# Moving the diagonal-level operands of the GLA intra-chunk product from the vector engine to the scalar engine, with its own semaphore

A Trainium2 kernel in raw Bass, reviewed for correctness before it was run.

## The reference

~~~python
import math
import jax, jax.numpy as jnp
from jax import lax
import numpy as np
D_MODEL = 1024
BATCH = 1
SEQ = 1024
DEPTH = 1
CTX_LEN = 256
GRID_W = 64
CHUNK = 64
NORM_EPS = 1e-6
GDN_HEADS = 4
GDN_DK = 128
GDN_DV = 128
GDN_QKV = 3 * GDN_HEADS * GDN_DK
GLA_HEADS = 4
GLA_DK = 64
GLA_DV = 128
GLA_RANK = 16
GLA_NORMALIZER = 16.0
D_FF = 2816
SPLITS = (GDN_HEADS * GDN_DK, GDN_HEADS * GDN_DK, GDN_HEADS * GDN_DV, GDN_HEADS * GDN_DV,
          2 * GDN_HEADS, 2 * GDN_HEADS,
          GLA_HEADS * GLA_DK, GLA_HEADS * GLA_DK, GLA_HEADS * GLA_DV, GLA_HEADS * GLA_DV, 2 * GLA_RANK)
D_IN_PROJ = sum(SPLITS)
MIX_WIDTH = GDN_HEADS * GDN_DV + GLA_HEADS * GLA_DV
kernel_name = "hybrid_gdn_gla_prefix_dit"
def _rms_norm(x, gain):
    xf = x.astype(jnp.float32)
    y = xf * lax.rsqrt(jnp.mean(xf * xf, axis=-1, keepdims=True) + NORM_EPS)
    return (y * gain).astype(x.dtype)
def _modulate(h, shift, scale):
    return h * (1.0 + scale) + shift
def _heads(t, n_heads):
    b, l, cdim = t.shape
    return t.reshape(b, l, n_heads, cdim // n_heads).transpose(0, 2, 1, 3)
def _merge_heads(t):
    b, h, l, d = t.shape
    return t.transpose(0, 2, 1, 3).reshape(b, l, h * d)
def _l2norm(t):
    return t * lax.rsqrt(jnp.sum(t * t, axis=-1, keepdims=True) + 1e-6)
def _flip(t):
    return jnp.flip(t, axis=2)
def _conv1d_centred(x, w):
    l = x.shape[1]
    xp = jnp.pad(x, ((0, 0), (1, 1), (0, 0)))
    return xp[:, :l] * w[0] + xp[:, 1:l + 1] * w[1] + xp[:, 2:] * w[2]
def _conv_grid_3x3(x, w, b):
    bsz, l, cdim = x.shape
    rows = l // GRID_W
    img = x.reshape(bsz, rows, GRID_W, cdim)
    out = lax.conv_general_dilated(img, w[:, :, None, :], window_strides=(1, 1), padding="SAME",
                                   dimension_numbers=("NHWC", "HWIO", "NHWC"), feature_group_count=cdim)
    return out.reshape(bsz, l, cdim) + b
def _to_chunks(t):
    b, h, l = t.shape[:3]
    t = t.reshape(b, h, l // CHUNK, CHUNK, *t.shape[3:])
    return jnp.moveaxis(t, 2, 0)
def _from_chunks(t):
    t = jnp.moveaxis(t, 0, 2)
    b, h, n, cs, d = t.shape
    return t.reshape(b, h, n * cs, d)
def _gdn_scan(q, k, v, g, beta, s0):
    q, k, v, g, beta = map(_to_chunks, (q, k, v, g, beta))
    dv = v.shape[-1]
    gc = jnp.cumsum(g, axis=-1)
    incl = jnp.tril(jnp.ones((CHUNK, CHUNK), dtype=bool))
    strict = jnp.tril(jnp.ones((CHUNK, CHUNK), dtype=bool), -1)
    diff = gc[..., :, None] - gc[..., None, :]
    decay = jnp.where(incl, jnp.exp(jnp.where(incl, diff, 0.0)), 0.0)
    kb = k * beta[..., None]
    lower = jnp.where(strict, jnp.einsum("nbhcd,nbhsd->nbhcs", kb, k) * decay, 0.0)
    rhs = jnp.concatenate([v * beta[..., None], kb * jnp.exp(gc)[..., None]], axis=-1)
    sol = lax.linalg.triangular_solve(jnp.eye(CHUNK, dtype=lower.dtype) + lower, rhs,
                                      left_side=True, lower=True, unit_diagonal=True)
    u, w = sol[..., :dv], sol[..., dv:]
    attn = jnp.einsum("nbhcd,nbhsd->nbhcs", q, k) * decay
    def step(S, xs):
        q_c, k_c, u_c, w_c, a_c, g_c = xs
        v_new = u_c - jnp.einsum("bhcd,bhde->bhce", w_c, S)
        o = (jnp.einsum("bhcd,bhde->bhce", q_c * jnp.exp(g_c)[..., None], S)
             + jnp.einsum("bhcs,bhse->bhce", a_c, v_new))
        g_last = g_c[..., -1:]
        S = S * jnp.exp(g_last)[..., None] + jnp.einsum(
            "bhcd,bhce->bhde", k_c * jnp.exp(g_last - g_c)[..., None], v_new)
        return S, o
    s_final, o = lax.scan(step, s0, (q, k, u, w, attn, gc))
    return _from_chunks(o), s_final
def _gla_scan(q, k, v, gk, s0):
    q, k, v, gk = map(_to_chunks, (q, k, v, gk))
    gc = jnp.cumsum(gk, axis=-2)
    incl = jnp.tril(jnp.ones((CHUNK, CHUNK), dtype=bool))[:, :, None]
    def step(S, xs):
        q_c, k_c, v_c, g_c = xs
        o_inter = jnp.einsum("bhcd,bhde->bhce", q_c * jnp.exp(g_c), S)
        diff = g_c[..., :, None, :] - g_c[..., None, :, :]
        dec = jnp.where(incl, jnp.exp(jnp.where(incl, diff, 0.0)), 0.0)
        attn = jnp.einsum("bhcd,bhsd,bhcsd->bhcs", q_c, k_c, dec)
        o = o_inter + jnp.einsum("bhcs,bhse->bhce", attn, v_c)
        g_last = g_c[..., -1:, :]
        S = S * jnp.exp(g_last)[..., 0, :, None] + jnp.einsum(
            "bhcd,bhce->bhde", k_c * jnp.exp(g_last - g_c), v_c)
        return S, o
    s_final, o = lax.scan(step, s0, (q, k, v, gc))
    return _from_chunks(o), s_final
def _bidirectional(scan_fn, lat_f, lat_b, ctx_f, ctx_b, s0):
    o_cf, s_cf = scan_fn(*ctx_f, s0)
    o_cb, s_cb = scan_fn(*[_flip(t) for t in ctx_b], s0)
    o_lf, _ = scan_fn(*lat_f, s_cf)
    o_lb, _ = scan_fn(*[_flip(t) for t in lat_b], s_cb)
    return o_lf + _flip(o_lb), o_cf + _flip(o_cb)
def _gdn_prepare(q, k, v, a, b, conv_w, a_log, dt_bias):
    qkv = jax.nn.silu(_conv1d_centred(jnp.concatenate([q, k, v], axis=-1), conv_w))
    q, k, v = jnp.split(qkv, 3, axis=-1)
    q = _l2norm(_heads(q, GDN_HEADS)) * (GDN_DK ** -0.5)
    k = _l2norm(_heads(k, GDN_HEADS))
    v = _heads(v, GDN_HEADS)
    bsz, l = a.shape[:2]
    a = a.reshape(bsz, l, 2, GDN_HEADS)
    g = -jnp.exp(a_log) * jax.nn.softplus(a + dt_bias)
    beta = jax.nn.sigmoid(b.reshape(bsz, l, 2, GDN_HEADS))
    return q, k, v, g.transpose(2, 0, 3, 1), beta.transpose(2, 0, 3, 1)
def _gla_prepare(q, k, v, lr, w_gk, b_gk):
    q = _heads(q, GLA_HEADS) * (GLA_DK ** -0.5)
    k = _heads(k, GLA_HEADS)
    v = _heads(v, GLA_HEADS)
    bsz, l = lr.shape[:2]
    lr = lr.reshape(bsz, l, 2, GLA_RANK)
    gk = jax.nn.log_sigmoid(jnp.einsum("blzr,zrc->zblc", lr, w_gk) + b_gk[:, None, None, :]) / GLA_NORMALIZER
    return q, k, v, _heads(gk[0], GLA_HEADS), _heads(gk[1], GLA_HEADS)
def _hybrid_mixer(h_lat, h_ctx, w_in, gdn_conv, gdn_a_log, gdn_dt_bias, gdn_norm,
                  gla_w_gk, gla_b_gk, gla_norm, w_out, with_ctx_out):
    idx = np.cumsum(SPLITS)[:-1].tolist()
    p_lat = jnp.split((h_lat @ w_in).astype(jnp.float32), idx, axis=-1)
    p_ctx = jnp.split((h_ctx @ w_in).astype(jnp.float32), idx, axis=-1)
    bsz = h_lat.shape[0]
    ql, kl, vl, gl, bl = _gdn_prepare(p_lat[0], p_lat[1], p_lat[2], p_lat[4], p_lat[5], gdn_conv, gdn_a_log, gdn_dt_bias)
    qc, kc, vc, gcx, bc = _gdn_prepare(p_ctx[0], p_ctx[1], p_ctx[2], p_ctx[4], p_ctx[5], gdn_conv, gdn_a_log, gdn_dt_bias)
    s0_a = jnp.zeros((bsz, GDN_HEADS, GDN_DK, GDN_DV), jnp.float32)
    o_a_lat, o_a_ctx = _bidirectional(
        _gdn_scan,
        (ql, kl, vl, gl[0], bl[0]), (ql, kl, vl, gl[1], bl[1]),
        (qc, kc, vc, gcx[0], bc[0]), (qc, kc, vc, gcx[1], bc[1]), s0_a)
    lq, lk, lv, lgf, lgb = _gla_prepare(p_lat[6], p_lat[7], p_lat[8], p_lat[10], gla_w_gk, gla_b_gk)
    cq, ck, cv, cgf, cgb = _gla_prepare(p_ctx[6], p_ctx[7], p_ctx[8], p_ctx[10], gla_w_gk, gla_b_gk)
    s0_b = jnp.zeros((bsz, GLA_HEADS, GLA_DK, GLA_DV), jnp.float32)
    o_b_lat, o_b_ctx = _bidirectional(
        _gla_scan,
        (lq, lk, lv, lgf), (lq, lk, lv, lgb),
        (cq, ck, cv, cgf), (cq, ck, cv, cgb), s0_b)
    def merge(o_a, z, o_b, gate, dtype):
        y_a = _merge_heads(_rms_norm(o_a, gdn_norm)) * jax.nn.silu(z)
        y_b = _merge_heads(_rms_norm(o_b, gla_norm)) * jax.nn.silu(gate)
        return (jnp.concatenate([y_a, y_b], axis=-1).astype(w_out.dtype) @ w_out).astype(dtype)
    y_lat = merge(o_a_lat, p_lat[3], o_b_lat, p_lat[9], h_lat.dtype)
    y_ctx = merge(o_a_ctx, p_ctx[3], o_b_ctx, p_ctx[9], h_ctx.dtype) if with_ctx_out else None
    return y_lat, y_ctx
def _conv_ffn(h, w_up, conv_w, conv_b, w_down, on_grid):
    u = h @ w_up
    u = _conv_grid_3x3(u, conv_w, conv_b) if on_grid else _conv1d_centred(u, conv_w[1]) + conv_b
    a, v = jnp.split(u, 2, axis=-1)
    return (jax.nn.silu(a) * v) @ w_down
def setup_inputs(seed: int = 0) -> dict:
    key = jax.random.key(seed)
    ks = jax.random.split(key, 24)
    n = jax.random.normal
    d = D_MODEL
    dt = jnp.exp(jax.random.uniform(ks[9], (DEPTH, 2, GDN_HEADS), minval=math.log(1e-3), maxval=math.log(0.1)))
    return {
        "x": n(ks[0], (BATCH, SEQ, d), jnp.float32),
        "c": n(ks[1], (BATCH, d), jnp.float32),
        "ctx": n(ks[2], (BATCH, CTX_LEN, d), jnp.float32),
        "c_ctx": n(ks[3], (d,), jnp.float32),
        "w_mod": n(ks[4], (DEPTH, d, 6 * d), jnp.float32) * d ** -0.5,
        "b_mod": n(ks[5], (DEPTH, 6 * d), jnp.float32) * 0.01,
        "norm1": 1.0 + 0.02 * n(ks[6], (DEPTH, d), jnp.float32),
        "w_in": n(ks[7], (DEPTH, d, D_IN_PROJ), jnp.float32) * d ** -0.5,
        "gdn_conv": n(ks[8], (DEPTH, 3, GDN_QKV), jnp.float32) * 3 ** -0.5,
        "gdn_a_log": jnp.log(jax.random.uniform(ks[10], (DEPTH, 2, GDN_HEADS), minval=1.0, maxval=16.0)),
        "gdn_dt_bias": dt + jnp.log(-jnp.expm1(-dt)),
        "gdn_norm": 1.0 + 0.02 * n(ks[11], (DEPTH, GDN_DV), jnp.float32),
        "gla_w_gk": n(ks[12], (DEPTH, 2, GLA_RANK, GLA_HEADS * GLA_DK), jnp.float32) * GLA_RANK ** -0.5,
        "gla_b_gk": 0.1 * n(ks[13], (DEPTH, 2, GLA_HEADS * GLA_DK), jnp.float32),
        "gla_norm": 1.0 + 0.02 * n(ks[14], (DEPTH, GLA_DV), jnp.float32),
        "w_out": n(ks[15], (DEPTH, MIX_WIDTH, d), jnp.float32) * MIX_WIDTH ** -0.5,
        "norm2": 1.0 + 0.02 * n(ks[16], (DEPTH, d), jnp.float32),
        "w_up": n(ks[17], (DEPTH, d, 2 * D_FF), jnp.float32) * d ** -0.5,
        "ffn_conv": n(ks[18], (DEPTH, 3, 3, 2 * D_FF), jnp.float32) / 3.0,
        "ffn_conv_b": 0.01 * n(ks[19], (DEPTH, 2 * D_FF), jnp.float32),
        "w_down": n(ks[20], (DEPTH, D_FF, d), jnp.float32) * D_FF ** -0.5,
        "final_norm": 1.0 + 0.02 * n(ks[21], (d,), jnp.float32),
    }
def reference(x, c, ctx, c_ctx, w_mod, b_mod, norm1, w_in, gdn_conv, gdn_a_log, gdn_dt_bias, gdn_norm,
              gla_w_gk, gla_b_gk, gla_norm, w_out, norm2, w_up, ffn_conv, ffn_conv_b, w_down, final_norm):
    sc_lat = jax.nn.silu(c)[:, None, :]
    sc_ctx = jax.nn.silu(c_ctx)
    for i in range(DEPTH):
        last = i == DEPTH - 1
        m_lat = jnp.split(sc_lat @ w_mod[i] + b_mod[i], 6, axis=-1)
        m_ctx = jnp.split(sc_ctx @ w_mod[i] + b_mod[i], 6, axis=-1)
        h_lat = _modulate(_rms_norm(x, norm1[i]), m_lat[0], m_lat[1])
        h_ctx = _modulate(_rms_norm(ctx, norm1[i]), m_ctx[0], m_ctx[1])
        y_lat, y_ctx = _hybrid_mixer(h_lat, h_ctx, w_in[i], gdn_conv[i], gdn_a_log[i], gdn_dt_bias[i], gdn_norm[i],
                                     gla_w_gk[i], gla_b_gk[i], gla_norm[i], w_out[i], not last)
        x = x + m_lat[2] * y_lat
        h_lat = _modulate(_rms_norm(x, norm2[i]), m_lat[3], m_lat[4])
        x = x + m_lat[5] * _conv_ffn(h_lat, w_up[i], ffn_conv[i], ffn_conv_b[i], w_down[i], True)
        if not last:
            ctx = ctx + m_ctx[2] * y_ctx
            h_ctx = _modulate(_rms_norm(ctx, norm2[i]), m_ctx[3], m_ctx[4])
            ctx = ctx + m_ctx[5] * _conv_ffn(h_ctx, w_up[i], ffn_conv[i], ffn_conv_b[i], w_down[i], False)
    return _rms_norm(x, final_norm)
_drawn_inputs = setup_inputs
def setup_inputs(seed=0):
    import zlib
    import numpy as np
    out = dict(_drawn_inputs(seed))
    spreads = {}
    factors = {'b_mod': 3.04,
     'norm1': 3.637,
     'gdn_norm': 22.363,
     'gla_b_gk': 2.762,
     'gla_norm': 25.128,
     'norm2': 14.099,
     'ffn_conv_b': 31.667,
     'final_norm': 7.215}
    for name, (base, spread) in spreads.items():
        noise = np.random.default_rng([zlib.crc32(name.encode()), seed]).standard_normal(out[name].shape)
        drawn = base * np.exp(spread * noise) if base else spread * noise
        out[name] = __import__('jax').numpy.asarray(drawn.astype(out[name].dtype))
    for name, factor in factors.items():
        out[name] = (out[name] * factor).astype(out[name].dtype)
    return out
~~~

## The kernel before

This version passed the check below.

Parts that the change does not touch are left out, as marked.

~~~python
from contextlib import ExitStack
import concourse.bass as bass
from concourse import mybir
F32 = mybir.dt.float32
F32R = mybir.dt.float32r
U8 = mybir.dt.uint8
BF16 = mybir.dt.bfloat16
ACT = mybir.ActivationFunctionType
ALU = mybir.AluOpType
AX_X = mybir.AxisListType.X
P = 128
D = 1024
KT = D // P
LAT = 1024
CTX = 256
TOK = LAT + CTX
NL = LAT // P
NC = CTX // P
NT = NL + NC
H = 4
HW = H * P
GRID = 64
ROWS = LAT // GRID
FF = 2816
FT = FF // P
EPS = 1e-6
LEVELS = 7
CV = 1 + LAT + 1 + CTX + 1
CO = CV - 2
CTX_AT = LAT + 1
ORDER = (8, 9, 0, 7, 1, 6, 2, 5, 3, 4)
SLOT = [ORDER.index(c) for c in range(NT)]
BATCHES = ((0, 4), (4, 4), (8, 2))
BLK = 32
BPITCH = BLK * P + BLK
SLABS = 2 * NT
# ... lines 37 to 42 left out
RANK = 16
BMOD, NORM1, NORM2, CONV, NGDN, NGLA, BGK, NPV = 0, 48, 56, 64, 100, 101, 102, 106
CTILES = 3 * H
NFC = 10 * 2 * FT // 4
# ... lines 47 to 62 left out
def program(nc, x, c, ctx, c_ctx, w_mod, b_mod, norm1, w_in, gdn_conv, gdn_a_log, gdn_dt_bias, gdn_norm,
            gla_w_gk, gla_b_gk, gla_norm, w_out, norm2, w_up, ffn_conv, ffn_conv_b, w_down, final_norm, out,
            stop=99):
    BASE = 16512
# ... lines 67 to 69 left out
    with es:
        sems = []
        def sem(name):
            sems.append(nc.alloc_semaphore(name))
# ... lines 74 to 78 left out
        PS = es.enter_context(nc.psum_tensor("PS", [P, 8, 512], F32))
# ... lines 80 to 141 left out
        MORD = (1, 2, 0, 3)
# ... lines 143 to 175 left out
        m_dram = nc.dram_tensor("modulation_spill", (P, 8, 512), F32, kind="Internal").ap()
        hhi_dram = nc.dram_tensor("h_high_spill", (P, KT, LAT), F32, kind="Internal").ap()
        hlo_dram = nc.dram_tensor("h_low_spill", (P, KT, LAT), F32, kind="Internal").ap()
        gwhi_dram = nc.dram_tensor("gate_w_high_spill", (2 * H, P, KT, P), F32, kind="Internal").ap()
        gwlo_dram = nc.dram_tensor("gate_w_low_spill", (2 * H, P, KT, P), F32, kind="Internal").ap()
# ... lines 181 to 188 left out
        w_img = nc.dram_tensor("gdn_w_image", (SLABS * 16 * BPITCH,), F32, kind="Internal").ap()
        x_img = nc.dram_tensor("gdn_x_image", (SLABS * 16 * BPITCH,), F32, kind="Internal").ap()
        xt_img = nc.dram_tensor("gdn_xt_image", (SLABS * 16 * BPITCH,), F32, kind="Internal").ap()
# ... lines 192 to 210 left out
        BANK = (0, 2, 5)
        PARTS = (((0, 512), (512, 512)),) + (((0, 512), (512, 512), (1024, 256)),) * 2
# ... lines 213 to 215 left out
        with nc.Block() as block:
# ... lines 217 to 502 left out
            def _(a):
# ... lines 504 to 516 left out
                def root0(t0, t1):
                    a.wait_ge(s_xs, t1)
                    a.activation(rms[:, t0:t1], ssq[:, t0:t1], ACT.Sqrt, scale=1.0 / D, bias=epsc[:, :]).then_inc(s_xr, 1)
                def h_tile(t):
                    u, row = t % 2, t // NL
# ... lines 522 to 539 left out
                def h_high(k):
                    if k:
                        a.wait_ge(s_hs, 32 * k)
                    else:
                        a.wait_ge(s_hta, 2 + NL)
                        a.wait_ge(s_htv, 2 + NL)
                        a.wait_ge(s_qd, 1)
                    a.activation(hsthi[:, :], hT[:, k, 0:LAT], ACT.Copy).then_inc(s_hsh, 1)
                x_stats(3, NL, NT)
                for t in range(NL, NT):
# ... lines 550 to 599 left out
                for b, (t0, w) in enumerate(PARTS[1]):
                    a.wait_ge(s_lm_, b + 1)
                    a.activation(lrab[:, t0:t0 + w], PS[0:48, b, 0:w], ACT.Copy).then_inc(s_le, 1)
            @block.vector
            def _(v):
                v.sem_inc(s_htv, 2)
                v.wait_ge(s_sc, 2)
                for k in range(KT):
                    if k % 4 == 0:
                        v.wait_ge(s_wm[0][k // 4], 16)
                    for w in range(2):
# ... lines 611 to 614 left out
                        else:
                            v.tensor_scalar(mac[:, w, :], wm[0][:, k, :], scol[:, k, w:w + 1], None, ALU.mult).then_inc(s_mac, 1)
                def mod_row(n):
                    v.wait_ge(s_mp, n + 1)
# ... lines 619 to 626 left out
                def normed(n, t0, t1):
# ... lines 628 to 630 left out
                    for t in range(t0, t1):
                        v.tensor_scalar(xt[:, t, :], xt[:, t, :], rstd[:, t:t + 1], None, ALU.mult).then_inc(s_xn, 1)
                def h_tile(t):
                    u, row = t % 2, t // NL
# ... lines 635 to 675 left out
                def conv(kind, h):
                    n = CO if kind else LAT
                    v.wait_ge(s_raw[kind], h + 1)
                    v.tensor_scalar(cv[kind][:, 0:n], raw[kind][:, 1:1 + n], tap(1, kind, h), None, ALU.mult).then_inc(s_cs[kind], 1)
                    for j in (0, 2):
                        v.wait_ge(s_cs[kind], h * 3 + (1 if j == 0 else 2))
# ... lines 682 to 706 left out
                def part(i):
                    for kk in range(4 * (i % 2), 4 * (i % 2) + 4):
# ... lines 709 to 716 left out
                        else:
                            v.tensor_scalar(macc[:, g_, :], w2, scol[:, kk, 0:1], None, ALU.mult).then_inc(s_ma, 1)
                def head(h, last_v):
                    conv(0, h)
# ... lines 721 to 764 left out
        GR = [[place(f"GR{u}{d}", [P, HW], (155.25, 159.25, 79)[u] + 2 * d) for d in range(2)] for u in range(3)]
# ... lines 766 to 775 left out
        v_dram = nc.dram_tensor("v_spill", (NT, P, HW), F32, kind="Internal").ap()
        a_dram = nc.dram_tensor("gdn_a_spill", (NL, 2, P, HW), F32, kind="Internal").ap()
        gc_rows = nc.dram_tensor("gdn_gc_rows", (2, NT, HW), F32, kind="Internal").ap()
        nb_rows = nc.dram_tensor("gdn_beta_rows", (SLABS * HW,), F32, kind="Internal").ap()
# ... lines 780 to 794 left out
        UNITS = []
# ... lines 796 to 802 left out
        UNIT = {u: n for n, u in enumerate(UNITS)}
        WCOL = [GV0 + j * P for j in range(H)] + [GQ0 + j * P for j in range(4)]
        STEPS_S = 2 + 2 * (BLK - 1)
# ... lines 806 to 810 left out
        XT = [[place(f"XT{u}{d}", [P, HW], 15 + 4 * u + 2 * d) for d in range(2)] for u in range(3)]
        X = [[place(f"X{u}{d}", [P, HW], 27 + 4 * u + 2 * d) for d in range(2)] for u in range(2)]
        W = [[place(f"W{u}{d}", [P, HW], 35 + 4 * u + 2 * d) for d in range(2)] for u in range(2)]
        A = [[place(f"A{u}{d}", [P, HW], 43 + 4 * u + 2 * d) for d in range(2)] for u in range(2)]
# ... lines 815 to 817 left out
        S = [place(f"S{d}", [P, HW], 51 + 2 * d) for d in range(2)]
        E = [[place(f"E{u}{d}", [P, HW], 142.25 + 4 * u + 2 * d) for d in range(2)] for u in range(2)]
        V = [[place(f"V{u}{d}", [P, HW], 150.25 + 4 * u + 2 * d) for d in range(2)] for u in range(2)]
# ... lines 821 to 826 left out
        og_dram = nc.dram_tensor("og_spill", (LAT, HW), F32, kind="Internal").ap()
# ... lines 828 to 835 left out
        KC = [[place(f"KC{i}{d}", [P, 2, P], (195, 205)[i] + d) for d in range(2)] for i in range(NC)]
        EC = [[place(f"EC{i}{d}", [P, 2, 1], 175.75 + 0.0625 * i + 0.03125 * d) for d in range(2)] for i in range(NC)]
        s_ca, s_ce = sem("context_k_args"), sem("context_k_factors")
        s_yz, s_hot = sem("y_zeroed"), sem("one_hot_zeroed")
        s_ogs = nc.alloc_semaphore("gdn_out_spilled")
# ... lines 841 to 859 left out
        with nc.Block() as block:
# ... lines 861 to 1183 left out
            def _(a):
# ... lines 1185 to 1213 left out
                def decay(j):
# ... lines 1215 to 1219 left out
                    a.wait_ge(s_za, 3 * j + 1)
                    a.activation(ga[:, :], ga[:, :], ACT.Exp, scale=-1.0).then_inc(s_za, 1)
                    a.wait_ge(s_za, 3 * j + 2)
                    a.activation(ga[:, :], ga[:, :], ACT.Ln, bias=1.0).then_inc(s_za, 1)
# ... lines 1224 to 1234 left out
                a.wait_ge(s_ga, 2)
                a.activation(gtmp[:, 1, :, :], gtmp[:, 1, :, :], ACT.Exp, scale=-1.0).then_inc(s_ga, 1)
                a.wait_ge(s_ga, 3)
                a.activation(gtmp[:, 1, :, :], gtmp[:, 1, :, :], ACT.Ln, bias=1.0).then_inc(s_ga, 1)
# ... lines 1239 to 1274 left out
                def whole(t, d):
                    r = slice(64 * d, 64 * d + 64)
                    a.wait_ge(s_p2[d], t + 1)
                    a.activation(heads(xt_of(t, d)[r, :])[:, :, 64 - 64 * d:128 - 64 * d],
                                 PS[r, 4 * d + 3, 256:512].rearrange("p (h x) -> p h x", h=H), ACT.Copy).then_inc(s_x2[d], 1)
                def decayed(t, d):
                    m = SLOT[chunk_of(d, t)[0]]
# ... lines 1282 to 1284 left out
                    for h in range(H):
                        kd = a.activation(hs(Kd[d], h), PS[:, 4 * d + 2, h * P:(h + 1) * P], ACT.Identity,
                                          scale=gexp[:, 1, d, m * H + h:m * H + h + 1])
                    kd.then_inc(s_kd[d], 1)
                def exps(t, d):
# ... lines 1290 to 1292 left out
                def vcopy(t, d):
                    a.wait_ge(s_vn[d], t + 1)
                    if t > NC:
                        a.wait_ge(s_o[d], t - NC)
                    a.activation(Vn[d][:, :], PS[:, 4 * d + 2, :], ACT.Copy).then_inc(s_vc[d], 1)
                def each(op, t):
                    for d in range(2):
                        op(t, d)
                def context_factors(i):
                    a.wait_ge(s_ca, 2 * i + 2)
                    for d in range(2):
                        at_ = (NL + (i if d == 0 else NC - 1 - i)) * P
                        last = at_ + (P - 1 if d == 0 else 0)
                        a.activation(EC[i][d][:, :, :], gP[:, d, :, last:last + 1], ACT.Exp, scale=1.0 / 16)
                        a.activation(KC[i][d][:, :, :], KC[i][d][:, :, :], ACT.Exp, scale=1.0 / 16).then_inc(s_ce, 1)
                each(exps, 0)
                each(decayed, 0)
# ... lines 1310 to 1320 left out
            def _(g):
# ... lines 1322 to 1380 left out
                def context_keys(i):
                    g.wait_ge(s_ce, 2 * i + 2)
                    for d in range(2):
                        at_ = (NL + (i if d == 0 else NC - 1 - i)) * P
                        g.tensor_tensor(KC[i][d][:, :, :], gk[:, :, at_:at_ + P], KC[i][d][:, :, :], ALU.mult)
                for t in range(NT):
                    for d in range(2):
# ... lines 1388 to 1396 left out
            def _(v):
# ... lines 1398 to 1465 left out
                for b, (m0, n) in enumerate(BATCHES):
                    for d in range(2):
                        o = 8 * m0 + 4 * n * d
                        v.tensor_scalar(nbo[:, o:o + 4 * n].rearrange("p (m h) -> p m h", h=H), beta[:, m0:m0 + n, 4 * d:4 * d + 4],
                                        -1.0, None, ALU.mult).then_inc(s_dt, 1)
                v.tensor_scalar(nbeta[:, :, :], beta[:, :, :], -1.0, None, ALU.mult).then_inc(s_dt, 1)
                v.wait_ge(s_gm, 1)
                v.tensor_copy(gsum[:, :, :, :].rearrange("p a b n -> p (a b n)"), PS[:, 3, 0:160]).then_inc(s_gd, 1)
                v.wait_ge(s_gd, 4)
                v.tensor_scalar(ngc[:, :, :], gsum[:, 0, :, :], -1.0, None, ALU.mult).then_inc(s_dt, 1)
                v.wait_ge(s_rt, 1)
                v.tensor_copy(rows[:, :, :], PS[0:2 * NT * H, 3, 256:512].rearrange("p (a x) -> p a x", a=2)).then_inc(s_rc, 1)
# ... lines 1478 to 1513 left out
                def scaled2(t, d):
                    m = SLOT[chunk_of(d, t)[0]]
                    r = slice(64 - 64 * d, 128 - 64 * d)
                    v.wait_ge(s_y2[d], t + 1)
                    if t:
# ... lines 1519 to 1574 left out
        Ex = [place(f"Ex{i}", [P, 2, 2, P], 94 + 2 * i) for i in range(2)]
        Qbd = [place(f"Qbd{i}", [P, 2, 2, P], 98 + 2 * i) for i in range(2)]
        Kt = [place(f"Kt{i}", [P, 2, P], 102 + i) for i in range(2)]
        AT = place("AT", [P, HW], 104)
        Eq = [place(f"Eq{i}", [P, 2, P], 106 + i) for i in range(2)]
        Qe = [place(f"Qe{i}", [P, 2, P], 108 + i) for i in range(2)]
        Ek = [place(f"Ek{i}", [P, 2, P], 110 + i) for i in range(2)]
        Kde = [place(f"Kde{i}", [P, 2, P], 112 + i) for i in range(2)]
        Kdt = [place(f"Kdt{i}", [P, 2, P], 114 + i) for i in range(2)]
        Sbd = [place(f"Sbd{i}", [P, 2, 2, P], 116 + 2 * i) for i in range(2)]
        hLhi = place("hLhi", [P, KT, 512], 15, F32R)
        hLlo = place("hLlo", [P, KT, 512], 31, F32R)
        HG = ((0, 2), (2, 4), (4, KT))
        s_hr = [[sem(f"h_again_in{r}{i}") for i in range(3)] for r in range(2)]
        s_gu = sem("gate_chunks_used")
        WORD = (0, 1, 4, 5, 2, 6, 3, 7)
        s_w4 = [sem(f"gate_weights_in{i}") for i in range(2)]
        s_m4, s_c4, s_sz = sem("gate_half_product"), sem("gate_half_copied"), [sem(f"gates_silu{i}") for i in range(2)]
        s_qz = sem("level_q_zeroed")
        s_tkg, s_tk5, s_tk6 = sem("gla_pool_tick"), sem("residual_tick"), sem("gated_product_tick")
        s_lq, s_lk, s_lx = sem("level_q_args"), sem("level_k_args"), sem("level_factors")
        s_lQ, s_lK, s_lp, s_lm = sem("level_q"), sem("level_k"), sem("level_product"), sem("level_merged")
        s_de, s_da, s_dk = two("gla_q_factor"), two("gla_k_arg"), two("gla_k_factor")
        s_qe2, s_kde, s_t2, s_kd2 = two("gla_q"), two("gla_k"), two("gla_k_turned"), two("gla_k_copied")
        s_o2, s_u2, s_s2 = two("gla_o"), two("gla_u"), two("gla_state")
        s_og2, s_wo = sem("o_of_backward_added"), [sem(f"w_out_in{k}") for k in range(KT)]
        TORD = (3, 4, 2, 1, 0, 5, 6, 7)
        wo = place("wo", [P, KT, D], 15)
        ogb = [place(f"ogb{i}", [P, HW], 47 + 2 * i) for i in range(2)]
        ogf = [place(f"ogf{i}", [P, HW], (120, 205)[i]) for i in range(2)]
        s_ogb = [sem(f"gdn_out_again_in{i}") for i in range(2)]
        ND = LEVELS + 1
        def og_of(t):
            return ogf[t] if t < 2 else ogb[t % 2]
        def cols(d, i, lat):
# ... lines 1610 to 1614 left out
        x1_dram = nc.dram_tensor("x1_spill", (LAT, D), F32, kind="Internal").ap()
# ... lines 1616 to 1637 left out
        W_AT = (175, 15)
# ... lines 1639 to 1647 left out
        mrow_dram = nc.dram_tensor("modulation_row", (4 * D,), F32, kind="Internal").ap()
# ... lines 1649 to 1663 left out
        HALF = LAT // 2
        TT = HALF // P
# ... lines 1666 to 1668 left out
        RAW_AT, HI_W_AT = (175, 187, 151, 163), (179, 143, 155, 167)
        HI_A_AT, LO_A_AT = (183, 147, 159, 171), (185, 149, 161, 173)
# ... lines 1671 to 1699 left out
        TAPS = [j for j in range(9) if j != 4]
# ... lines 1701 to 1706 left out
        with nc.Block() as block:
            @block.sync
            def _(sp):
# ... lines 1710 to 1724 left out
                        for i in range(3):
                            if i < 2:
                                sp.wait_ge(s_gu, i + 1)
                            else:
                                sp.wait_ge(s_m4, 8)
                            h_again(1, i)
                    if u == 3:
                        sp.wait_ge(s_ogs, 16 * NL)
                        for d in range(2):
                            sp.wait_ge(s_t2[d], NC)
                        for p in range(2):
                            t = TORD[p]
                            sp.dma_start(ogf[p][:, :], og_dram[t * P:(t + 1) * P, :]).then_inc(s_ogb[p], 16)
                for n, k in enumerate(WORD):
                    if n == 4:
                        sp.wait_ge(s_lQ, NL * ND)
                        sp.wait_ge(s_lK, NL * LEVELS + 1)
                        sp.wait_ge(s_qe2[1], NL)
                        sp.dma_start(bm8[:, :], b_mod[0].rearrange("(j n) -> j n", n=512)[4:12, :]).then_inc(s_bm, 16)
                        for i in range(4):
                            sp.dma_start(mg[i][:, :, :], m_dram[:, 2 * i:2 * i + 2, :]).then_inc(s_mg[i], 16)
                    if n == 0:
                        sp.wait_ge(s_gu, 3)
                    if n == 4:
                        sp.wait_ge(s_gu, 4)
                    if n == 6:
                        sp.wait_ge(s_m4, 4 * H)
                    sp.dma_start(wo[:, k, :], w_out[0][k * P:(k + 1) * P, :]).then_inc(s_wo[k], 16)
                def og_row(t):
                    sp.wait_ge(s_5y, t - 1)
                    sp.dma_start(ogb[t % 2][:, :], og_dram[TORD[t] * P:(TORD[t] + 1) * P, :]).then_inc(s_ogb[t % 2], 16)
# ... lines 1756 to 1818 left out
            def _(g):
                g.sem_inc(s_lK, 1)
                g.sem_inc(s_lp, 1)
                def k_args(i):
                    for d in range(2):
# ... lines 1824 to 1829 left out
                def decayed(i):
                    for d in range(2):
                        c, at_ = cols(d, i, True)
                        if i < NL - 1:
                            g.wait_ge(s_dk[d], i + 1)
                            if i:
                                g.wait_ge(s_t2[d], i + NC)
                            g.tensor_tensor(Kde[d][:, :, :], gk[:, :, at(at_, P)], Ek[d][:, :, :], ALU.mult).then_inc(s_kde[d], 1)
                        g.wait_ge(s_de[d], i + 1)
                        g.tensor_tensor(Qe[d][:, :, :], gq[:, :, at(at_, P)], Eq[d][:, :, :], ALU.mult).then_inc(s_qe2[d], 1)
                def body(i, t):
                    gf, gb, kk = (gP[:, 0, :, at(i * P, P)], gP[:, 1, :, at(i * P, P)], gk[:, :, at(i * P, P)])
                    for l in range(LEVELS + 1):
                        if l < LEVELS:
# ... lines 1844 to 1850 left out
                        if l >= 1:
                            g.wait_ge(s_lx, i * LEVELS + l)
                            if l > 1:
                                g.wait_ge(s_lp, i * ND + (l - 1))
                            elif i:
                                g.wait_ge(s_lp, i * ND)
                            g.tensor_tensor(Kt[(l - 1) % 2][:, :, :], kk, Ex[(l - 1) % 2][:, 1, :, :], ALU.mult).then_inc(s_lK, 1)
                        if l == 2 and i < NL - 1:
                            k_args(i)
# ... lines 1860 to 1897 left out
            def _(pe):
# ... lines 1899 to 1905 left out
                        if blk_ == 0 and k in (0, 2, 4):
                            pe.wait_ge(s_hr[r][k // 2], 32)
                        pe.matmul(PS[:, 3, :], zwhi[u % 2][:, k, :], hLhi[:, k, :], start=(k == 0), stop=False)
                        pe.matmul(PS[:, 3, :], zwhi[u % 2][:, k, :], hLlo[:, k, :], start=False, stop=False)
                        mm = pe.matmul(PS[:, 3, :], zwlo[u % 2][:, k, :], hLhi[:, k, :], start=False, stop=(k == KT - 1))
                    if k1 == KT:
                        mm.then_inc(s_m4, 1)
                    elif blk_ == 2 * H - 1:
                        mm.then_inc(s_gu, 1)
                GATE_FIRST = (None, None, (0, 0, 2), (0, 2, 5), (0, 5, 8), (1, 0, 2), (1, 2, 4))
                GATE_AT = (None, (0, 0, 3), (0, 3, 6), (0, 6, 8), (1, 0, 2), (1, 2, 4), None)
                GATE_MID = (None, (0, 0, 2), (0, 2, 4), (0, 4, 6), (0, 6, 8), (1, 0, 2), (1, 2, 4))
                GATE_LAST = (None, (0, 0, 3), (0, 3, 6), (0, 6, 8), (1, 0, 4), (1, 4, 6), (1, 6, 8))
                def level(i, l):
                    u = l % 2
                    pe.wait_ge(s_lQ, i * ND + (l + 1))
                    if l < LEVELS:
                        pe.wait_ge(s_lK, i * LEVELS + (l + 2))
                    for p in range(2):
                        mm = pe.matmul(PS[:, u, 2 * p * P:2 * (p + 1) * P], Kt[u][:, p, :],
                                       Qbd[u][:, p, :, :].rearrange("p a n -> p (a n)"), start=True, stop=True)
                    mm.then_inc(s_lp, 1)
                def turned(t):
                    if t:
                        pe.wait_ge(s_kd2[1], t)
                    for d in range(2):
                        if t >= NC:
                            pe.wait_ge(s_kde[d], t - NC + 1)
                        for p in range(2):
                            tr = pe.transpose(PS[:, 2, (2 * d + p) * P:(2 * d + p + 1) * P],
                                              (KC[t][d] if t < NC else Kde[d])[:, p, :], ident[:, :])
                        tr.then_inc(s_t2[d], 1)
# ... lines 1938 to 1948 left out
                def body(i, t):
# ... lines 1950 to 1975 left out
                    c, at_ = cols(0, i, True)
                    pe.wait_ge(s_lm, i * ND + ND)
                    for h in range(H):
                        mm = pe.matmul(PS[:, 4, h * P:(h + 1) * P], AT[:, h * P:(h + 1) * P],
# ... lines 1980 to 1991 left out
                def project(t, half):
                    b = (2, 6)[t % 2] + half
                    if half == 0:
                        pe.wait_ge(s_5l, t + 1)
                        if t >= 2:
                            pe.wait_ge(s_5x, t - 1)
                    cols = slice(half * 512, (half + 1) * 512)
                    for n, h in enumerate(WORD if t == 0 else ()):
                        if half == 0:
# ... lines 2001 to 2075 left out
                def part(i, t):
                    f, u = i % FT, i % NB7
                    tok = slice(t * P, (t + 1) * P)
                    if i == FT:
                        pe.wait_ge(s_7e, t + 1)
                    halves_of = (slice(0, 512), slice(512, 1024))
                    for half, cols in enumerate(halves_of):
                        pe.matmul(PS[:, 2 * t + half, :], ahi[u][:, tok], wrhi[u][:, cols], start=(f == 0), stop=False)
# ... lines 2084 to 2112 left out
            def _(a):
                def q_factor(d, i):
                    c, at_ = cols(d, i, True)
                    if i:
                        a.wait_ge(s_s2[d], i + NC + 1)
                    a.activation(Eq[d][:, :, :], gP[:, d, :, at(at_, P)], ACT.Exp, scale=1.0 / 16).then_inc(s_de[d], 1)
                def gate_copy(u):
                    r, blk_ = divmod(u, 2 * H)
                    a.wait_ge(s_m4, u + 1)
                    a.activation(sz[:, 4 * r:4 * r + 4, blk_, :], PS[:, 3, :].rearrange("p (t x) -> p t x", x=P), ACT.Copy).then_inc(s_c4, 1)
                def k_factor(d, i):
                    a.wait_ge(s_da[d], i + 1)
                    a.activation(Ek[d][:, :, :], Ek[d][:, :, :], ACT.Exp, scale=1.0 / 16).then_inc(s_dk[d], 1)
                def k_copies(t):
                    a.wait_ge(s_t2[1], t + 1)
                    for d in range(2):
                        a.wait_ge(s_t2[d], t + 1)
                        a.activation(Kdt[d][:, :, :].rearrange("p a n -> p (a n)"), PS[:, 2, 2 * d * P:2 * (d + 1) * P], ACT.Copy).then_inc(s_kd2[d], 1)
                def body(i, t):
                    for l in range(LEVELS):
                        if l or i == 0:
                            factors(i, l)
                        if l == 1 and i:
                            gate_copy(2 * i - 1)
                        if i == 0 and l < NC:
                            k_copies(l)
                        if l == (4 if i % H else 5):
                            gate_copy(2 * i)
                        if l == 1:
                            for d in range(2):
                                q_factor(d, i)
                        if l == 3 and i < NL - 1:
                            for d in range(2):
                                k_factor(d, i)
                    if i + 1 < NL:
                        factors(i + 1, 0)
                    if i < NL - 1:
                        k_copies(t)
                def factors(i, l):
                    a.wait_ge(s_lq, i * LEVELS + (l + 1))
                    a.wait_ge(s_lk, i * LEVELS + (l + 1))
                    e = Ex[l % 2][:, :, :, :]
                    a.activation(e, e, ACT.Exp, scale=1.0 / 16).then_inc(s_lx, 1)
                for i in range(NL):
                    body(i, i + NC)
                def high(f):
                    for k in range(2):
                        a.wait_ge(s_6w[k][f % 2], 16 * (f // 2) + 16)
                        a.activation(whi[k][f % 2][:, :, :], wu[k][f % 2][:, :, :], ACT.Copy).then_inc(s_wh[k], 1)
                def centre(k, f):
                    b = 4 * (f % 2) + 2 * k
                    a.wait_ge(s_6m[k], f + 1)
                    if k == 0 and f >= 2:
                        a.wait_ge(s_6g, f - 1)
                    a.activation(target(k, f), PS[:, b:b + 2, :].rearrange("p a n -> p (a n)"), ACT.Identity,
                                 scale=tap_col(4, k, f), bias=tap_col(9, k, f)).then_inc(s_6c[k], 1)
                def squares(t):
                    if t:
# ... lines 2171 to 2175 left out
                def root1(t):
                    a.wait_ge(s_5s, t + 1)
                    a.activation(ort[:, :], oss[:, :], ACT.Sqrt, scale=1.0 / P, bias=epsc[:, :]).then_inc(s_5r, 1)
                def silus(half):
                    a.wait_ge(s_c4, 4 * H - 1 + half)
                    for t in range(4 * half, 4 * half + 4):
                        a.activation(sz[:, t, :, :], sz[:, t, :, :], ACT.Silu).then_inc(s_sz[half], 1)
                def w_high(k):
                    a.wait_ge(s_wo[k], 16)
                    a.activation(wohi[:, k, :], wo[:, k, :], ACT.Copy).then_inc(s_woh, 1)
                def y_high(t):
                    a.wait_ge(s_5e, t + 1)
                    if t >= 2:
                        a.wait_ge(s_5w, t - 1)
                    a.activation(yhi[t % 2][:, :, :], yT[t % 2][:, :, :], ACT.Copy).then_inc(s_5h, 1)
                def h2_evac(t):
                    a.wait_ge(s_5u, t + 1)
                    a.wait_ge(s_mc, 2)
                    for k in range(4):
                        ev = a.activation(h2T[:, TORD[t], k, :], PS[:, 4, k * P:(k + 1) * P], ACT.Identity,
                                          scale=gain[:, 2 * KT + k:2 * KT + k + 1], bias=mods[:, 3 * KT + k, 0:1])
                    ev.then_inc(s_5va, 1)
                def h2_high(t):
                    a.wait_ge(s_5vv, t + 1)
                    a.wait_ge(s_5va, t + 1)
                    a.activation(h2hi[:, TORD[t], :, :], h2T[:, TORD[t], :, :], ACT.Copy).then_inc(s_hh, 1)
                def second(t):
                    a.wait_ge(s_5a, t + 1)
                    junk = og2[:, 3:5, :].rearrange("p h n -> p (h n)") if t < 5 else osq[:, :, :].rearrange("p h n -> p (h n)")
                    a.activation(junk, xr[t % 2][:, :], ACT.Square,
                                 accum_out=ss2[:, :]).then_inc(s_5z, 1)
                    a.wait_ge(s_5z, t + 1)
                    a.activation(rt2[:, :], ss2[:, :], ACT.Sqrt, scale=1.0 / D, bias=epsc[:, :]).then_inc(s_5rt, 1)
                squares(0)
                silus(0)
                root1(0)
                gate_copy(4 * H - 1)
                a.wait_ge(s_lQ, NL * ND)
                a.wait_ge(s_qe2[1], NL)
                squares(1)
                a.wait_ge(s_o2[0], NL)
                for k in WORD[0:2]:
                    w_high(k)
                y_high(0)
                root1(1)
                for k in WORD[2:]:
                    w_high(k)
                silus(1)
                y_high(1)
                for t in range(NL):
                    if t >= 2:
                        h2_evac(t - 2)
                    if t + 2 < NL:
# ... lines 2229 to 2245 left out
                def high7(i):
                    f, u, p = i % FT, i % NB7, i // FT
                    a.wait_ge(s_7w[u], 16 * (i // NB7) + 16)
                    a.activation(wrhi[u][:, :], wr[u][:, :], ACT.Copy).then_inc(s_7h, 1)
                    a.wait_ge(s_6g, f + 1)
                    a.activation(ahi[u][:, :], act[f][:, p * HALF:(p + 1) * HALF], ACT.Copy).then_inc(s_7ah, 1)
                def silu(f):
                    a.wait_ge(s_6v[0], f + 1)
# ... lines 2254 to 2257 left out
                def root(t, n):
                    a.wait_ge(s_7s, t + n)
                    a.activation(frt[:, t:t + n], fss[:, t:t + n], ACT.Sqrt, scale=1.0 / D, bias=epsc[:, :]).then_inc(s_7r, 1)
                for f in range(FT - 1):
                    centre(0, f)
# ... lines 2263 to 2283 left out
            def _(v):
# ... lines 2285 to 2304 left out
                def add_o(d, i, seed):
                    c, at_ = cols(d, i, True)
                    v.wait_ge(s_o2[d], i + 1)
                    if d == 0:
                        v.wait_ge(s_og2, i + 1)
                    o = og2[:, c, :]
                    if seed:
                        ad = v.tensor_copy(o, PS[:, 4 + d, :])
                    else:
                        ad = v.tensor_tensor(o, PS[:, 4 + d, :], o, ALU.add)
                    ad.then_inc(s_og2, 1) if d else None
                def q_factors(i, l):
                    v.wait_ge(s_lx, i * LEVELS + (l + 1))
                    for hf in range(2):
                        r = slice(64 * hf, 64 * hf + 64)
                        q_ = v.tensor_tensor(Qbd[l % 2][r, :, hf, :], gq[r, :, i * P:(i + 1) * P], Ex[l % 2][r, 0, :, :], ALU.mult)
                    q_.then_inc(s_lQ, 1)
                def diagonal(i):
                    u = LEVELS % 2
                    v.wait_ge(s_lp, i * ND + LEVELS)
                    for hf in range(2):
                        r = slice(64 * hf, 64 * hf + 64)
                        v.tensor_scalar(Qbd[u][r, :, hf, :], gq[r, :, i * P:(i + 1) * P], 2.0, None, ALU.mult)
                    v.tensor_scalar(Kt[u][:, :, :], gk[:, :, i * P:(i + 1) * P], 1.0, None, ALU.mult).then_inc(s_lQ, 1)
                def merged(i, l):
                    v.wait_ge(s_lp, i * ND + (l + 2))
                    if l:
                        v.wait_ge(s_lm, i * ND + l)
                    lvl = LEVELS - 1 - l if l < LEVELS else LEVELS
                    v.copy_predicated(heads(AT[:, :]), both[:, lvl, :].unsqueeze(1).to_broadcast([P, H, P]),
                                      heads(PS[:, l % 2, :])).then_inc(s_lm, 1)
                q_args(0, 0)
                for u in range(2):
                    v.memset(Qbd[u][:, :, :, :], 0.0).then_inc(s_qz, 1)
                q_args(1, 0)
                v.wait_ge(s_qz, 2)
                def state(t):
                    for d in range(2):
                        last = P - 1 if d == 0 else 0
# ... lines 2344 to 2347 left out
                        for p in range(2):
                            for hf in range(2):
                                r = slice(64 * hf, 64 * hf + 64)
                                st = v.scalar_tensor_tensor(out=Sbd[d][r, p, hf, :], in0=Sbd[d][r, p, hf, :],
                                                            scalar=Eq[d][r, p, last:last + 1] if t >= NC else EC[t][d][r, p, 0:1],
                                                            in1=PS[r, 6 + d, (2 * p + hf) * P:(2 * p + hf + 1) * P],
                                                            op0=ALU.mult, op1=ALU.add)
                        st.then_inc(s_s2[d], 1)
                def body(i, t, seed):
                    if i == 0:
                        q_factors(0, 0)
                        for d in range(2):
                            v.memset(Sbd[d][:, :, :, :], 0.0).then_inc(s_s2[d], 1)
                    for l in range(1, LEVELS + 1):
                        if 2 <= l + 1 < LEVELS:
                            v.wait_ge(s_lQ, i * ND + l)
                            q_args(l + 1, i * P)
                        if l < LEVELS:
                            q_factors(i, l)
                        else:
                            diagonal(i)
                        merged(i, l - 1)
                        if i == 0 and l in (1, 3):
                            state(l // 2)
                    if i + 1 < NL:
                        v.wait_ge(s_lQ, i * ND + LEVELS)
                        for l in range(2):
                            q_args(l, (i + 1) * P)
                        q_factors(i + 1, 0)
                    if i == NL - 1:
                        v.wait_ge(s_m4, 4 * H - 1)
                        reduced(0)
                        scaled(0)
                    merged(i, LEVELS)
                    if i == 0:
                        v.wait_ge(s_ogs, 16 * NL)
                    add_o(1, i, seed)
                    if i < NL - 1:
                        state(t)
                    add_o(0, i, seed)
                for i in range(NL):
# ... lines 2389 to 2416 left out
                def second(t):
# ... lines 2418 to 2420 left out
                    if t:
                        v.wait_ge(s_5u, t)
                    v.tensor_scalar(xn2[:, :], xr[t % 2][:, :], rs2[:, 0:1], None, ALU.mult).then_inc(s_5n, 1)
                gated_y(0)
                reduced(1)
                y_low(0)
                scaled(1)
                def w_low(half, n):
                    c, k = slice(half * 512, (half + 1) * 512), WORD[n]
                    v.wait_ge(s_woh, n + 1)
                    v.tensor_tensor(wolo[:, k, c], wo[:, k, c], wohi[:, k, c], ALU.subtract).then_inc(s_wolv[half], 1)
# ... lines 2432 to 2532 left out
_INS = ["x", "c", "ctx", "c_ctx", "w_mod", "b_mod", "norm1", "w_in", "gdn_conv", "gdn_a_log", "gdn_dt_bias", "gdn_norm",
        "gla_w_gk", "gla_b_gk", "gla_norm", "w_out", "norm2", "w_up", "ffn_conv", "ffn_conv_b", "w_down", "final_norm"]
def kernel(**inputs):
# ... lines 2536 to 2541 left out
    for name in _INS:
        a = _np.ascontiguousarray(inputs[name])
        arrays[f"in_{name}_dram"] = a
        args.append(nc.dram_tensor(f"in_{name}_dram", a.shape, _mybir.dt.from_np(a.dtype), kind="ExternalInput").ap())
    args.append(nc.dram_tensor("out_0_dram", (1, LAT, D), F32, kind="ExternalOutput").ap())
# ... lines 2547 to 2550 left out
~~~

## The change

The last of the eight level products per tile, the diagonal one, needs `2 * gq` in `Qbd[1]` and a plain copy of `gk` in `Kt[1]`. The change builds both with scalar-engine `ACT.Copy` activations after that engine's level factors, which takes three instructions per tile off the busy vector queue. A new semaphore `s_ld` announces them. `s_lQ` then counts only the seven factor levels, so its waits move from multiples of `ND` to multiples of `LEVELS`, and the tensor engine waits on `s_lm` for the PSUM bank that vector program order used to protect.

~~~diff
--- before.py
+++ after.py
@@ -1590,8 +1590,9 @@
         WORD = (0, 1, 4, 5, 2, 6, 3, 7)
         s_w4 = [sem(f"gate_weights_in{i}") for i in range(2)]
         s_m4, s_c4, s_sz = sem("gate_half_product"), sem("gate_half_copied"), [sem(f"gates_silu{i}") for i in range(2)]
         s_qz = sem("level_q_zeroed")
+        s_ld = sem("diagonal_level")
         s_tkg, s_tk5, s_tk6 = sem("gla_pool_tick"), sem("residual_tick"), sem("gated_product_tick")
         s_lq, s_lk, s_lx = sem("level_q_args"), sem("level_k_args"), sem("level_factors")
         s_lQ, s_lK, s_lp, s_lm = sem("level_q"), sem("level_k"), sem("level_product"), sem("level_merged")
         s_de, s_da, s_dk = two("gla_q_factor"), two("gla_k_arg"), two("gla_k_factor")
@@ -1736,9 +1737,10 @@
                             t = TORD[p]
                             sp.dma_start(ogf[p][:, :], og_dram[t * P:(t + 1) * P, :]).then_inc(s_ogb[p], 16)
                 for n, k in enumerate(WORD):
                     if n == 4:
-                        sp.wait_ge(s_lQ, NL * ND)
+                        sp.wait_ge(s_lQ, NL * LEVELS)
+                        sp.wait_ge(s_ld, NL)
                         sp.wait_ge(s_lK, NL * LEVELS + 1)
                         sp.wait_ge(s_qe2[1], NL)
                         sp.dma_start(bm8[:, :], b_mod[0].rearrange("(j n) -> j n", n=512)[4:12, :]).then_inc(s_bm, 16)
                         for i in range(4):
@@ -1917,10 +1919,13 @@
                 GATE_MID = (None, (0, 0, 2), (0, 2, 4), (0, 4, 6), (0, 6, 8), (1, 0, 2), (1, 2, 4))
                 GATE_LAST = (None, (0, 0, 3), (0, 3, 6), (0, 6, 8), (1, 0, 4), (1, 4, 6), (1, 6, 8))
                 def level(i, l):
                     u = l % 2
-                    pe.wait_ge(s_lQ, i * ND + (l + 1))
-                    if l < LEVELS:
+                    if l == LEVELS:
+                        pe.wait_ge(s_ld, i + 1)
+                        pe.wait_ge(s_lm, i * ND + LEVELS - 1)
+                    else:
+                        pe.wait_ge(s_lQ, i * LEVELS + (l + 1))
                         pe.wait_ge(s_lK, i * LEVELS + (l + 2))
                     for p in range(2):
                         mm = pe.matmul(PS[:, u, 2 * p * P:2 * (p + 1) * P], Kt[u][:, p, :],
                                        Qbd[u][:, p, :, :].rearrange("p a n -> p (a n)"), start=True, stop=True)
@@ -2143,12 +2148,20 @@
                                 q_factor(d, i)
                         if l == 3 and i < NL - 1:
                             for d in range(2):
                                 k_factor(d, i)
+                    diagonal(i)
                     if i + 1 < NL:
                         factors(i + 1, 0)
                     if i < NL - 1:
                         k_copies(t)
+                def diagonal(i):
+                    u = LEVELS % 2
+                    a.wait_ge(s_lp, i * ND + LEVELS)
+                    for hf in range(2):
+                        r = slice(64 * hf, 64 * hf + 64)
+                        a.activation(Qbd[u][r, :, hf, :], gq[r, :, i * P:(i + 1) * P], ACT.Copy, scale=2.0)
+                    a.activation(Kt[u][:, :, :], gk[:, :, i * P:(i + 1) * P], ACT.Copy).then_inc(s_ld, 1)
                 def factors(i, l):
                     a.wait_ge(s_lq, i * LEVELS + (l + 1))
                     a.wait_ge(s_lk, i * LEVELS + (l + 1))
                     e = Ex[l % 2][:, :, :, :]
@@ -2209,9 +2222,9 @@
                 squares(0)
                 silus(0)
                 root1(0)
                 gate_copy(4 * H - 1)
-                a.wait_ge(s_lQ, NL * ND)
+                a.wait_ge(s_lQ, NL * LEVELS)
                 a.wait_ge(s_qe2[1], NL)
                 squares(1)
                 a.wait_ge(s_o2[0], NL)
                 for k in WORD[0:2]:
@@ -2318,15 +2331,8 @@
                     for hf in range(2):
                         r = slice(64 * hf, 64 * hf + 64)
                         q_ = v.tensor_tensor(Qbd[l % 2][r, :, hf, :], gq[r, :, i * P:(i + 1) * P], Ex[l % 2][r, 0, :, :], ALU.mult)
                     q_.then_inc(s_lQ, 1)
-                def diagonal(i):
-                    u = LEVELS % 2
-                    v.wait_ge(s_lp, i * ND + LEVELS)
-                    for hf in range(2):
-                        r = slice(64 * hf, 64 * hf + 64)
-                        v.tensor_scalar(Qbd[u][r, :, hf, :], gq[r, :, i * P:(i + 1) * P], 2.0, None, ALU.mult)
-                    v.tensor_scalar(Kt[u][:, :, :], gk[:, :, i * P:(i + 1) * P], 1.0, None, ALU.mult).then_inc(s_lQ, 1)
                 def merged(i, l):
                     v.wait_ge(s_lp, i * ND + (l + 2))
                     if l:
                         v.wait_ge(s_lm, i * ND + l)
@@ -2359,19 +2365,17 @@
                         for d in range(2):
                             v.memset(Sbd[d][:, :, :, :], 0.0).then_inc(s_s2[d], 1)
                     for l in range(1, LEVELS + 1):
                         if 2 <= l + 1 < LEVELS:
-                            v.wait_ge(s_lQ, i * ND + l)
+                            v.wait_ge(s_lQ, i * LEVELS + l)
                             q_args(l + 1, i * P)
                         if l < LEVELS:
                             q_factors(i, l)
-                        else:
-                            diagonal(i)
                         merged(i, l - 1)
                         if i == 0 and l in (1, 3):
                             state(l // 2)
                     if i + 1 < NL:
-                        v.wait_ge(s_lQ, i * ND + LEVELS)
+                        v.wait_ge(s_lQ, i * LEVELS + LEVELS)
                         for l in range(2):
                             q_args(l, (i + 1) * P)
                         q_factors(i + 1, 0)
                     if i == NL - 1:
~~~

## The check

The check is the build for the chip, then a run in the instruction-level simulator with its race detector on. The run must end, and the outputs must be finite and agree with the reference within bounds. The ways it can end:

A. it passes
B. a data race: two accesses to the same memory (SBUF, PSUM or DRAM) that nothing orders, a PSUM bank conflict among them
C. a semaphore race: a wait that different increments can meet, or an increment or clear that is not ordered with a wait and can change what the wait sees
D. deadlock or hang: instructions wait on each other for ever, whether the build finds the cycle, the simulator stops, or the run times out
E. NaN or inf turns up in an output or on the way
F. wrong values: finite, but they differ from the reference by more than the check allows
G. a read of memory that was never written or still holds another tile's data, or an access out of bounds
H. the build refuses the kernel: no space, an operand or instruction that the hardware rules do not allow, or a check of the builder such as low-precision accumulation
I. the chip stops the program with an error

## The review, before the run

Constants: LEVELS = 7, ND = 8, NL = 8. The diagonal is level 7 and uses `Qbd[1]`, `Kt[1]` and PSUM bank 1, as do levels 1, 3 and 5.

**PSUM bank 1 (riskiest).** The old diagonal ran on the vector engine after `merged(i, 5)`, so its `s_lQ` increment also meant that bank 1 had been read. The scalar engine gives no such promise. The replacement is `pe.wait_ge(s_lm, i * ND + LEVELS - 1)`, which is 8i+6. `merged` increments `s_lm` eight times per tile, and merges 0 to 5 bring it to exactly 8i+6. For levels 0 to 6, `q_factors(i, l)` still follows the merge that last read the same bank. That is `merged(i-1, 6)` for level 0 and `merged(i-1, 7)` for level 1.

**`Qbd[1]` and `Kt[1]` before the diagonal.** `a.wait_ge(s_lp, i * ND + LEVELS)` is 8i+7. One of these is the Pool's initial `sem_inc`, so 8i+6 products are done, through level 5 of tile i. That product had waited for the vector's `Qbd` write and the Pool's `Kt` write. The Pool's initial increment precedes every PE increment, because level 0 needs `s_lK` at 2.

**The same buffers afterwards.** The vector writes `Qbd[1]` again in `q_factors(i+1, 1)`, after `merged(i, 7)` waits for `s_lp` at 8i+9. The Pool writes `Kt[1]` again at l = 2 after `s_lp` reaches 8(i+1)+1. Both values include product 7, which waited for `s_ld`. The increment sits on the last of three in-order activations, the same idiom as `kd.then_inc`.

**Recounted `s_lQ` waits.**
- PE waits for 7i+l+1.
- The vector waits for 7i+l before `q_args(l+1)`, meaning `q_factors(i, l-1)` is done.
- The vector waits for 7i+7 before the next tile's arguments.
- SP and the scalar engine wait for 56, which equals the final total.

No shown wait keeps the old multiple; one left at 64 would never be met.

**`gq` and `gk` overwritten.** SP adds `sp.wait_ge(s_ld, NL)` before it loads `bm8` and `mg`, so the new scalar reads are covered. The scalar engine does not wait for `s_ld` before `squares(1)`. However, `root1(0)` already waits for `s_5s`, which should come from the vector's `reduced(0)`. That consumes `squares(0)`, issued after `diagonal(7)`. `w_high` also follows `s_o2[0]` at NL, whose last product waits for `s_lm` at 64 and hence for product 7. Vector writes in `reduced(0)` and `scaled(0)` before `merged(7, 7)` are ordered through the same squares.

**Deadlock.** `diagonal(i)` needs product 5, whose factors the scalar engine issued earlier. The following `factors(i+1, 0)` already depended on `merged(i, 6)`, a later event, so the new wait adds no cycle. At the last tile the vector waits for squares before `merged(7, 7)`, and those squares follow a diagonal that needs only product 5. `silus(0)` needs 15 gate copies, all issued in the bodies.

**Operands and numerics.** Input and output are `[64, 2, 128]` views on the same partitions. `Kt` is `[128, 2, 128]`. By the Trainium skill's page "ScalarE: Activation LUTs", an ACTIVATE computes func(scale·in + bias) and copy is in every table set, so `scale=2.0` gives the same exact doubling. Every element that was written is still written, and the zeroed off-blocks stay untouched.

**Semaphores.** `s_ld` is made by `sem`, like its neighbours, and only the scalar engine increments it. One more must fit the limit.

Least trust: the hand-off of bank 1 at level 7, and any `s_lQ` wait in the omitted lines. The arithmetic of the first is exact.

A 89%, B 4%, C 1%, D 3%, E 0.5%, F 1%, G 0.5%, H 1%, I 0%.

Forecast: A

## The result

The version passed the check.

## An earlier try

An earlier version of this change failed with a data race:

~~~text
PsumBankConflict: PSUM bank conflict (core 0): PE WRITE(PS) and the earlier DVE READ(PS) both use PSUM bank 1, partitions 0-31, and nothing orders them: the earlier instruction is DVE instruction #816 and engine PE is only synchronized with DVE instructions through #815. Two engines may not access one 2048-byte PSUM bank within the same 32-partition quadrant at the same time, reads included and whether or not their bytes overlap (here partitions 0-127 on DVE and 0-127 on PE): the bank is one single-ported RAM per partition and the hardware does not arbitrate. On trn2 the NEFF runs to completion and NRT reports TRAINIUM_NC_ERROR_TYPE_PSUM_COLLISION (NRT_EXEC_COMPLETED_WITH_ERR, code 1004), a colliding read can return corrupted data and a colliding Activation or DVE write is mostly dropped; measured for every pairing of a PE write, an Activation read or write and a DVE read or write in one block, clean across quadrants and across banks. Order the two with a semaphore wait, or put them on different banks. (neuron-cc's scheduler fences such pairs, in a pass concourse does not run; Tile serializes the accesses to each PSUM bank.)
[cut]
~~~

From that version to this one:

~~~diff
--- before.py
+++ after.py
@@ -1916,18 +1916,19 @@
                         mm.then_inc(s_gu, 1)
                 GATE_FIRST = (None, None, (0, 0, 2), (0, 2, 5), (0, 5, 8), (1, 0, 2), (1, 2, 4))
                 GATE_AT = (None, (0, 0, 3), (0, 3, 6), (0, 6, 8), (1, 0, 2), (1, 2, 4), None)
                 GATE_MID = (None, (0, 0, 2), (0, 2, 4), (0, 4, 6), (0, 6, 8), (1, 0, 2), (1, 2, 4))
                 GATE_LAST = (None, (0, 0, 3), (0, 3, 6), (0, 6, 8), (1, 0, 4), (1, 4, 6), (1, 6, 8))
                 def level(i, l):
                     u = l % 2
                     if l == LEVELS:
                         pe.wait_ge(s_ld, i + 1)
+                        pe.wait_ge(s_lm, i * ND + LEVELS - 1)
                     else:
                         pe.wait_ge(s_lQ, i * LEVELS + (l + 1))
                         pe.wait_ge(s_lK, i * LEVELS + (l + 2))
                     for p in range(2):
                         mm = pe.matmul(PS[:, u, 2 * p * P:2 * (p + 1) * P], Kt[u][:, p, :],
                                        Qbd[u][:, p, :, :].rearrange("p a n -> p (a n)"), start=True, stop=True)
                     mm.then_inc(s_lp, 1)
                 def turned(t):
                     if t:
~~~

## Which parts matter

Each of these was run through the same check:

- the change without its part at lines 1740 to 1922 (from `sp.wait_ge(s_lQ, NL * ND)`) of the kernel before: deadlocked ("DeadlockException: Deadlock detected! / simulate(): machine quiescent with 8 timeline(s) still parked — deadlock: /   core 0 I-11698: parked on SemWait { wait: SyncWait { sync_type: semaphore, id: 109, ant_name: Some("gate_half_product"), wait_mode: sem_ge_imm, wait_value: Some(2), wait_reg: None }, receive_overhead_ns: 8 }")
- the change without its part at lines 2147 to 2151 (from `if i + 1 < NL:`) of the kernel before: deadlocked ("DeadlockException: Deadlock detected! / simulate(): machine quiescent with 13 timeline(s) still parked — deadlock: /   core 0 I-11703: parked on SemWait { wait: SyncWait { sync_type: semaphore, id: 109, ant_name: Some("gate_half_product"), wait_mode: sem_ge_imm, wait_value: Some(2), wait_reg: None }, receive_overhead_ns: 8 }")
- the change without its part at lines 2322 to 2363 (from `def diagonal(i):`) of the kernel before: deadlocked ("DeadlockException: Deadlock detected! / simulate(): machine quiescent with 14 timeline(s) still parked — deadlock: /   core 0 I-11713: parked on SemWait { wait: SyncWait { sync_type: semaphore, id: 118, ant_name: Some("level_q_args"), wait_mode: sem_ge_imm, wait_value: Some(10), wait_reg: None }, receive_overhead_ns: 4 }")

## Why

The version passed: the build, the run, the race detector and the comparison were all clean.

**PSUM bank 1 at level 7.** In the kernel before, the vector's `diagonal(i)` came after `merged(i, 5)` in program order. Its `s_lQ` increment therefore also told PE that the last read of bank 1 was over. The scalar engine's `s_ld` cannot say that, because `a.wait_ge(s_lp, i * ND + LEVELS)` only proves that product 5 is written.

The earlier try lacked one shown line, `pe.wait_ge(s_lm, i * ND + LEVELS - 1)`, and stopped with "PE WRITE(PS) and the earlier DVE READ(PS) both use PSUM bank 1". The count is exact: `merged` increments `s_lm` eight times per tile, and merges 0 to 5 bring it to 8i+6. The message says PE was synchronized one vector instruction short. That fits level 6's wait, which covers `q_factors(i, 6)`; the next vector work is `merged(i, 5)`. A value one lower would leave `merged(i, 5)` uncovered again (not run).

**`Qbd[1]` and `Kt[1]`.** `s_lp` at 8i+7 includes the Pool's initial 1, so product 5 of tile i is done before the scalar engine writes. PE reads after `pe.wait_ge(s_ld, i + 1)`. The next vector write follows `merged(i, 7)`, and the next Pool write waits for `s_lp` at 8(i+1)+1. Both values include product 7.

**The recount of `s_lQ`.** It now rises seven times per tile.

- With the old vector wait `i * ND + l`, the vector stops at tile 1, l = 1. It asks for 9 while the count is 8, and the ninth increment is its own `q_factors(1, 1)`, placed after the wait. `q_args(2, P)` also follows that wait, so `s_lq` stays at 9. `factors(1, 2)` asks for 10, which is the printed park on "level_q_args" with value 10.
- Without the SP and PE part, PE keeps `i * ND + (l + 1)`. By `level(1, 6)` at the latest this cannot be met. It asks for 15, and the fifteenth increment is `q_factors(2, 0)`, which the vector issues after `merged(1, 6)`, which waits for that very product. SP's 64 could never be met either, since the total is 56. The printed park is `s_m4` at 2, the value `gate_copy(1)` asks for, between `factors(1, 1)` and `factors(1, 2)` in the scalar queue. PE owes that increment.

**The producer itself.** Without the scalar engine's part, nothing increments `s_ld`. PE parks at level 7 of tile 0. The scalar engine runs on to `gate_copy(1)` and parks on `s_m4` at 2, as printed.

**No new cycle.** `diagonal(i)` waits only for product 5, whose factors the scalar engine issued earlier. The `factors(i+1, 0)` after it already depended on `merged(i, 6)`.

**Numerics.** `scale=2.0` and a plain copy match the old multiplications by 2.0 and 1.0, and the zeroed blocks are not touched.

**Not settled.** The gate pieces sit in omitted PE lines, so which old wait stops PE first is open. No run removed only SP's `s_ld` wait or the scalar engine's changed `s_lQ` wait. No timing is shown.

## On a chip

The simulator pass leaves open whether the move saves time on a chip: the Trainium skill's page "VectorE: DVE Perf Modes" says that ScalarE and VectorE instructions reading SBUF pay a fixed extra latency on trn2, and nothing printed times the three activations. For correctness, the `s_lm` wait must hold on the chip too, since the skill's "PSUM — Partial Sum Buffer" says the hardware does not arbitrate a shared bank.

## The review in hindsight

The forecast was right. The deciding step was "The old diagonal ran on the vector engine after `merged(i, 5)`, so its `s_lQ` increment also meant that bank 1 had been read. The scalar engine gives no such promise." It then counted merges 0 to 5 to exactly 8i+6. The earlier try, which lacked only that wait, failed on that bank, so the first of the two places named as least trusted is one where a missing wait does fail.

The recount of `s_lQ` was right as well, and two runs with parts left out deadlocked on old multiples. The review noted that a wait left at 64 would never be met. It did not work out that a stale per-tile wait already stops the kernel in tile 1. That is a gap in detail, not an error.

## What to carry to other kernels

When work moves from one engine to another, list everything its old semaphore increment implied through program order, not only the data it produced; here it also released a PSUM bank. Replace each implied promise with a wait whose value is counted from the increments. When a semaphore loses an increment per trip, recount every wait on it for the second trip, because a stale multiple can look right in the first.
